# A change to a kernel

A Trainium2 kernel in raw Bass. Each change is traced through the code before it is run; then its result is given, and at the end why.

## The inputs

From the reference program:

~~~python
D_MODEL = 1024
BATCH = 1
SEQ = 512
DEPTH = 1
GRID_W = 64
CTX_LEN = 256
MIX_WIDTH = D_MODEL
RWKV_WIDTH = MIX_WIDTH // 2
HEAD_SIZE = 64
RWKV_HEADS = RWKV_WIDTH // HEAD_SIZE
FNET_WIDTH = MIX_WIDTH - RWKV_WIDTH
FNET_GROUPS = 8
FNET_GROUP_W = FNET_WIDTH // FNET_GROUPS
DECAY_LORA = 64
ICLR_LORA = 64
GATE_LORA = 128
N_DIR = 2
SHIFT_WIDTH = 3 * RWKV_WIDTH + N_DIR * (DECAY_LORA + ICLR_LORA + GATE_LORA)
IN_WIDTH = SHIFT_WIDTH + FNET_WIDTH
N_EXPERTS = 32
TOP_K = 4
D_FF = D_MODEL
SWIGLU_LIMIT = 7.0
SWIGLU_ALPHA = 1.702
EXPERT_BLOCK = 128
DEEPNORM_ALPHA = (2.0 * DEPTH) ** 0.25
DEEPNORM_BETA = (8.0 * DEPTH) ** -0.25
LN_EPS = 1e-5
GN_EPS = 64e-5
DEPTH_2 = 2
HEAD_DIM = 64
Q_BLOCK = 128
ROPE_THETA = 10000.0
EPS = 1e-6
NSA_HEADS = 8
NSA_KV_GROUPS = 2
NSA_CMP_LEN = 32
NSA_CMP_STRIDE = 16
NSA_CMP_HIDDEN = 128
NSA_SEL_LEN = 64
NSA_SEL_TOPK = 16
NSA_WINDOW = 512
FORCE_SCORE = 1e9
NSA_WIDTH = NSA_HEADS * HEAD_DIM
NSA_KV_WIDTH = NSA_KV_GROUPS * HEAD_DIM
def setup_inputs(seed=0):
    out = dict(first_inputs(seed))
    for name, value in second_inputs(seed + 1).items():
        if name != "x":
            out[name + "_2"] = value
    return out
def setup_inputs(seed=0):
    import zlib
    import numpy as np
    out = dict(_drawn_inputs(seed))
    spreads = {}
    factors = {'c_ctx': 2.88,
     'b_ada': 3.591,
     'w2_decay': 8.0,
     'a0': 3.39,
     'a2_iclr': 3.948,
     'r_k': 7.457,
     'k_k': 5.135,
     'k_a': 5.708,
     'gn_g': 8.0,
     'gn_b': 8.0,
     'b_fno': 8.0,
     'b_router': 8.0,
     'b1': 8.0,
     'b2': 8.0,
     'norm_g_2': 3.075,
     'mem_norm_g_2': 8.0,
     'nsa_q_norm_2': 8.0,
     'nsa_k_norm_2': 8.0,
     'cmp_pe_k_2': 8.0,
     'cmp_pe_v_2': 4.24,
     'fox_q_norm_2': 8.0,
     'fox_k_norm_2': 8.0,
     'mem_q_norm_2': 8.0,
     'mem_k_norm_2': 8.0}
    for name, (base, spread) in spreads.items():
        noise = np.random.default_rng([zlib.crc32(name.encode()), seed]).standard_normal(out[name].shape)
        drawn = base * np.exp(spread * noise) if base else spread * noise
        out[name] = __import__('jax').numpy.asarray(drawn.astype(out[name].dtype))
    for name, factor in factors.items():
        out[name] = (out[name] * factor).astype(out[name].dtype)
    return out
~~~

## The kernel

This version passes the check below. Parts that the changes do not touch are left out, as marked.

~~~python
from contextlib import ExitStack, contextmanager
import numpy as np
import concourse.bass as bass
from concourse import mybir
F32 = mybir.dt.float32
F32R = mybir.dt.float32r
I32 = mybir.dt.int32
U32 = mybir.dt.uint32
ALU = mybir.AluOpType
ACT = mybir.ActivationFunctionType
AX_X = mybir.AxisListType.X
P = 128
# ... lines 13 to 41 left out
              ((896, 1024), (1152, 1280), (1280, 1304), (3352, 3360)), ((2840, 3352),))
ROW_PLACE = ((0, 0), (0, 512), (0, 1024), (0, 1536), (0, 2048), (1, 0), (1, 288))
SILU_PIECES = ((1304, 1816), (3360, 3872), (4384, 4896))
NCMP = 31
RING = 20
LATE_SLOTS = 4
EARLY = 9
RING_AT = 229344 - RING * 8192
MAXB = 64
def constants():
    p = np.arange(P)[:, None]
    f = np.arange(P)[None, :]
    same = (p // CH) == (f // CH)
    small = {
        "ident": p == f,
        "upto": p <= f,
        "before": p < f,
        "ones": np.ones((P, P)),
        "iota": np.broadcast_to(f, (P, P)),
        "causal": np.where(f <= p, 0.0, NEG),
        "edges": np.broadcast_to(64.0 * np.arange(1, 9)[None, :], (P, 8)),
        "token": P * np.arange(TT)[None, :] + p - SEQ,
        "lane": 2 * (SEQ + p % 64) + p // 64,
        "headrow": (p % 32) == np.arange(8)[None, :],
        "halves": (p // 64) == (f // 64),
        "eye32": (p % E) == np.arange(E)[None, :],
        "tie": np.broadcast_to(np.arange(E)[None, :] / 64.0, (P, E)),
        "turn": np.broadcast_to((23 * np.arange(E) % E)[None, :], (P, E)),
    }
    lane, step = p % CH, np.arange(CH)[None, :]
    mixing = {
        "headones": same,
        "dirs": np.concatenate([lane < step, lane <= step, lane > step, lane >= step], 1),
        "restart": np.broadcast_to(np.arange(ALLT) % CH != 0, (P, ALLT)),
        "eye2": lane == step,
        "row0": np.broadcast_to(p % 32 == 0, (P, P)),
    }
    for b in (1, 2, 4, 8, 16, 32):
        pair = (lane // (2 * b)) == (step // (2 * b))
        low = pair & ((lane // b) % 2 == 1) & ((step // b) % 2 == 0)
        up = pair & ((lane // b) % 2 == 0) & ((step // b) % 2 == 1)
        mixing[f"near{b}"] = np.concatenate([low, up], 1)
        mixing[f"turned{b}"] = np.concatenate([up, low], 1)
    t = np.arange(SEQ)
    n = np.arange(32)
    ok = (n[None, :] < NCMP) & (n[None, :] * 16 + 31 <= t[:, None])
    def rows(a):
        return a.reshape(TT, P, -1).transpose(1, 0, 2).reshape(P, -1)
    small["cmpok"] = rows(ok)
    small["cmpadd"] = rows(np.where(ok, 0.0, NEG))
    half = 32
    ang = t[:, None].astype(np.float32) * (np.float32(10000.0) ** (-np.arange(half, dtype=np.float32) / half))
    small["cos"] = rows(np.cos(ang))
    small["sin"] = rows(np.sin(ang))
    k = 2 * np.pi * ((t[:, None] * t[None, :]) % SEQ) / SEQ
    j = np.arange(CH)
    q = 2 * np.pi * ((j[:, None] * j[None, :]) % CH) / CH
    norm = 1.0 / np.sqrt(SEQ * CH)
    big = {
        "dftc": rows(np.cos(k)),
        "dfts": rows(np.sin(k)),
        "chc": np.kron(np.eye(2), np.cos(q) * norm),
        "chs": np.kron(np.eye(2), -np.sin(q) * norm),
    }
    common = sum(a.shape[1] for a in small.values())
    small.update(mixing)
    def pack(tables):
        at, where, parts = 0, {}, []
        for name, a in tables.items():
            a = np.asarray(a, np.float32)
            where[name] = (at, a.shape[1])
            at += a.shape[1]
            parts.append(a)
        return np.ascontiguousarray(np.concatenate(parts, 1)), where
    return pack(small), pack(big), common
(SMALL, SMALL_AT), (BIG, BIG_AT), COMMON = constants()
class Chain:
    def __init__(self, eng, sem):
        self.eng, self.sem, self.n = eng, sem, 0
    def __call__(self, ins):
# ... lines 122 to 136 stand in the diff
    shape[axis] = n
    return ap.to_broadcast(shape)
def turn(nc, bank, ident, groups):
    with stage(nc, "turned", "evac_v", "evac_a") as (block, turned, evac_v, evac_a):
        @block.tensor
        def _(pe):
            for g, (srcs, _) in enumerate(groups):
                if g >= 4:
                    pe.wait_ge(evac_v if g % 2 == 0 else evac_a, (g - 4) // 2 + 1)
                at = 0
                for s in srcs:
                    n, m = s.shape[0], s.shape[1]
                    last = pe.transpose(bank[g % 4][0:m, at:at + n], s, ident[0:n, 0:n])
                    at += n
                last.then_inc(turned, 1)
        def copies(eng, g):
            dst = groups[g][1]
            return dst, bank[g % 4][0:dst.shape[0], 0:dst.size() // dst.shape[0]]
        @block.vector
        def _(dve):
            for g in range(0, len(groups), 2):
                dve.wait_ge(turned, g + 1)
                dst, src = copies(dve, g)
                dve.tensor_copy(dst, src if dst.ndim == 2 else src.rearrange("p (a b) -> p a b", a=dst.shape[1])).then_inc(evac_v, 1)
        @block.scalar
        def _(act):
            for g in range(1, len(groups), 2):
                act.wait_ge(turned, g + 1)
                dst, src = copies(act, g)
                act.activation(dst, src if dst.ndim == 2 else src.rearrange("p (a b) -> p a b", a=dst.shape[1]), ACT.Copy).then_inc(evac_a, 1)
def front(nc, A, ps, T, Q, ring, first_weights, H, spill):
    S = T["s"]
    nq = 4
    ada_names = [f"ada_in{i}" for i in range(len(ring))]
    with stage(nc, *ada_names, "lat_in", "ctx_in", "tab_in", "col_in", "ln_in", "c_in", "w_first", "sig_ready", "wide_ready", "prod", "part_out",
               "cols", "mapped", "sel_ready", "var_ready", "root_ready", "scaled", "turned", "turned_out", "normed", "spilled", "hi_done", "lo_done",
               "dve_step", "pool_step") as sems:
        block, ada_in = sems[0], sems[1:1 + len(ring)]
        (lat_in, ctx_in, tab_in, col_in, ln_in, c_in, w_first, sig_ready, wide_ready, prod, part_out, cols, mapped, sel_ready, var_ready,
         root_ready, scaled, turned, turned_out, normed, spilled, hi_done, lo_done, dve_step, pool_step) = sems[1 + len(ring):]
        w = A["w_ada"][0].rearrange("(k p) n -> p k n", p=P)
        x = T["xn"]
        mv = Q["stats"][:, 0:2 * TA].rearrange("p (t s) -> p t s", s=2)
        six = Q["stats"][:, 16:16 + 12 * TA].rearrange("p (t h s) -> p t h s", h=2, s=6)
        T_BANKS = (5, 6, 7)
        groups = [(t, h) for t in range(TA) for h in range(2)]
        jobs = [(0, k) for k in range(KD)] + [(1, k) for k in range(KD)]
        def rows_at(v, k):
            return Q["latT"][:, k, :] if v == 0 else Q["ctxT"][:, k, :]
        def result(v, k, which):
            return H[("lat_", "ctx_")[v] + which][:, k, :]
        @block.sync
        def _(sp):
            sp.dma_start(x[:, 0:TT, :], A["x"][0].rearrange("(t p) d -> p t d", p=P)).then_inc(lat_in, 16)
            sp.dma_start(x[:, TT:TA, :], A["ctx"][0].rearrange("(t p) d -> p t d", p=P)).then_inc(ctx_in, 16)
            for n in range(nq):
                if n >= len(ring):
                    sp.wait_ge(prod, n - len(ring) + 1)
                sp.dma_start(ring[n % len(ring)][:, :, :], w[:, :, n * 512:(n + 1) * 512]).then_inc(ada_in[n % len(ring)], 16)
            first_w = A["w_in"][0].rearrange("(k p) n -> p k n", p=P)
            for i, to in enumerate(first_weights):
                sp.dma_start(to, first_w[:, :, i * 256:(i + 1) * 256]).then_inc(w_first, 16)
            sp.wait_ge(normed, TT)
            sp.dma_start(spill[:, 0:4096].rearrange("p (t d) -> p t d", t=TT), x[:, 0:TT, :]).then_inc(spilled, 16)
            sp.wait_ge(w_first, 16 * len(first_weights))
            sp.wait_ge(spilled, 16)
        @block.scalar
        def _(act):
            act.dma_start(Q["c2"][:, 0:KD], A["c"][0].rearrange("(k p) -> p k", p=P)).then_inc(c_in, 16)
            act.dma_start(Q["c2"][:, KD:2 * KD], A["c_ctx"].rearrange("(k p) -> p k", p=P)).then_inc(c_in, 16)
            act.dma_start(T["small"][:, :], A["small"][:, 0:COMMON]).then_inc(tab_in, 16)
            act.dma_start(Q["col"][:, 0:16], A["b_ada"][0, 0:2 * D].rearrange("(k p) -> p k", p=P)).then_inc(col_in, 16)
            act.dma_start(Q["col"][:, 16:24], A["ln0_b"].rearrange("(k p) -> p k", p=P)).then_inc(col_in, 16)
            act.dma_start(Q["col"][:, 24:32], A["ln0_g"].rearrange("(k p) -> p k", p=P)).then_inc(col_in, 16)
            act.dma_start(Q["gain"][:, :], A["ln0_g"].partition_broadcast(P)).then_inc(ln_in, 16)
            act.dma_start(Q["bias"][:, :], A["ln0_b"].partition_broadcast(P)).then_inc(ln_in, 16)
            act.wait_ge(c_in, 32)
            act.activation(Q["csig"][:, :], Q["c2"][:, :], ACT.Sigmoid).then_inc(sig_ready, 1)
            for v, ts in enumerate((slice(0, TT), slice(TT, TA))):
                act.wait_ge(var_ready, v + 1)
# ... lines 217 to 297 left out
        def _(pe):
            def strips(n):
                pe.wait_ge(ada_in[n % len(ring)], 16 * (n // len(ring) + 1))
# ... lines 301 to 348 left out
def project_in(nc, A, bank, T, H, ring, whi, wlo, F):
# ... lines 350 to 352 left out
    with stage(nc, *names, "mu_in", "mu_ready", "lat", "ctx", "padded", "kept", "dve_step", "padded_used", "shift_done", "squashed", "w_hi", "w_lo",
               "wf_zeroed", "tab_in", "par_in", "mix_in") as sems:
        block, w_in = sems[0], sems[1:1 + nb]
        mu_in, mu_ready, lat, ctx, padded, kept, dve_step, padded_used, shift_done, squashed, w_hi, w_lo, wf_zeroed, tab_in, par_in, mix_in = sems[1 + nb:]
# ... lines 357 to 468 left out
def load_head(sp, A, rows, weights, l, c, memt, landed):
    sp.dma_start(rows[:, :, :], memt[l]).then_inc(landed, 16)
# ... lines 471 to 473 left out
def head_rows(pe, ps, bank, rows, weights, m):
    for k in range(KD):
        mm = pe.matmul(ps[:, bank, m * 256:(m + 1) * 256], rows[:, k, m * P:(m + 1) * P], weights[:, k, :, :].rearrange("p s d -> p (s d)"),
# ... lines 477 to 481 left out
def rwkv_prepare(nc, A, ps, T, W, c, memt, kvrows, kv1_in):
    S = T["s"]
# ... lines 484 to 487 left out
    with stage(nc, "low", "sig", "sq_in", "sumsq", "capped", "root", "inverse", "spread", "exp_in", "exps", "rk_ready", "rk_sum",
# ... lines 489 to 500 left out
        def _(sp):
            if c == 0:
                load_head(sp, A, W["memT1"], W["wkv1"], 1, 0, memt, kv1_in)
# ... lines 504 to 507 left out
        def _(pe):
# ... lines 509 to 534 left out
            pe.wait_ge(kv1_in, 48 * (c + 1))
# ... lines 536 to 636 left out
    S = T["s"]
# ... lines 638 to 903 left out
def load_modulation(sp, A, W, c, ada_in):
    w = A["w_ada"][0].rearrange("(k p) n -> p k n", p=P)
    for q in range(2):
        at = (4 + 2 * c + q) * 512
        for half in range(2):
            sp.dma_start(W["ada"][2 * q + half], w[:, 4 * half:4 * half + 4, at:at + 512]).then_inc(ada_in, 16)
    at = (4 + 2 * c) * 512
    sp.dma_start(W["adab"][:, :], A["b_ada"][:, at:at + 1024]).then_inc(ada_in, 16)
def rwkv_scan(nc, A, ps, T, W, c, memt, kv0_in, ada_in):
# ... lines 913 to 916 left out
    with stage(nc, "zeroed", "moved0", "moved1", "state0", "state1", "seen", "added", "based") as (
# ... lines 918 to 920 left out
        def _(sp):
            load_head(sp, A, W["memT0"], W["wkv0"], 0, c, memt, kv0_in)
            load_modulation(sp, A, W, c, ada_in)
        @block.gpsimd
        def _(pool):
# ... lines 926 to 931 left out
            rows = W["base"][:, :].rearrange("p (g s) -> p g s", s=P)
            pool.tensor_tensor(rows, rows, bc(T["gnb"][:, c * P:(c + 1) * P], 1, 8), ALU.add).then_inc(based, 1)
# ... lines 934 to 969 left out
def rwkv_output(nc, A, ps, T, W, c, memt, kvrows, kv0_in, kv1_in, ada_in, mods, mods_kept):
    S = T["s"]
    with stage(nc, "gates", "var_in", "root", "rw", "turned", "dve_step", "act_step", "kv_prod", "kv_out", "kv_kept", "ada_prod", "part_out", "ada_sum",
# ... lines 973 to 977 left out
        def _(sp):
            if c < 3:
                load_head(sp, A, W["memT1"], W["wkv1"], 1, c + 1, memt, kv1_in)
# ... lines 981 to 983 left out
            sp.dma_start(mods[:, c * 1024:(c + 1) * 1024], W["modrow"][:, :]).then_inc(mods_kept, 16)
            sp.wait_ge(kv_kept, 32)
        @block.tensor
        def _(pe):
# ... lines 988 to 992 left out
            pe.wait_ge(kv0_in, 48 * (c + 1))
            head_rows(pe, ps, 4, W["memT0"], W["wkv0"], 0)
            head_rows(pe, ps, 4, W["memT0"], W["wkv0"], 1).then_inc(kv_prod, 1)
            pe.wait_ge(ada_in, 80 * (c + 1))
# ... lines 997 to 1010 left out
        def _(act):
# ... lines 1012 to 1019 left out
            if c:
                act.wait_ge(mods_kept, 16 * c)
# ... lines 1022 to 1129 left out
def mix_out(nc, A, ps, T, spill, H, K, N, kvrows, mods, mods_kept):
    S = T["s"]
    with stage(nc, "w_in0", "w_in1", "w_in2", "w_in3", "x_in", "gate_in", "mod_in", "row_hi", "row_lo", "hi_done", "lo_done", "prod", "dve_step", "pool_step",
               "kv_in", "kv_mean", "kv_root") as sems:
        block, w_in, (x_in, gate_in, mod_in, row_hi, row_lo, hi_done, lo_done, prod, dve_step, pool_step, kv_in, kv_mean, kv_root) = sems[0], sems[1:5], sems[5:]
# ... lines 1135 to 1138 left out
        def _(sp):
# ... lines 1140 to 1145 left out
            sp.wait_ge(mods_kept, 64)
# ... lines 1147 to 1216 left out
def settle(nc, A, ps, T, R, M, N, sums, rows_in, raw_in, stored, kmt):
    S = T["s"]
# ... lines 1219 to 1222 left out
    with stage(nc, "b_in", "var_ready", "root_ready", "scaled", "normed", "taken", "h_ready", "kept", "saved", "turned", "ht_out", "high", "pool_step",
               "in_", "logit", "logit_out", "top", "e4", "sel", "gated", "rank", "gt_turned", "gt_out", "listed", "list_prod", "dve_step",
               "kt", "kt_out", "kt_saved", "zeroed", "spare") as (
            block, b_in, var_ready, root_ready, scaled, normed, taken, h_ready, kept, saved, turned, ht_out, high, pool_step,
            in_, logit, logit_out, top, e4, sel, gated, rank, gt_turned, gt_out, listed, list_prod, dve_step,
            kt, kt_out, kt_saved, zeroed, spare):
        @block.sync
        def _(sp):
# ... lines 1231 to 1235 left out
            for g in range(EARLY):
                sp.dma_start(M["raw"][:, (g + LATE_SLOTS) % RING, :, :], piece_source(A, g // 12, g % 12)).then_inc(raw_in[g], 16)
# ... lines 1238 to 1306 left out
        def _(act):
# ... lines 1308 to 1315 left out
            for t in range(TT):
# ... lines 1317 to 1319 left out
                act.dma_start(rows_in[t * P:(t + 1) * P, :], h[:, t, :]).then_inc(stored, 16)
# ... lines 1321 to 1330 left out
            act.wait_ge(top, 1)
# ... lines 1332 to 1338 left out
        def _(dve):
# ... lines 1340 to 1356 left out
            dve.tensor_tensor(T["g4"][:, :, :], R["m8"][:, :, 0:TOPK], bc(R["m8"][:, :, 0], 2, TOPK), ALU.subtract).then_inc(top, 1)
# ... lines 1358 to 1388 left out
            done(dve.tensor_tensor(place, bc(S("turn"), 2, E), bc(key, 1, E), ALU.is_equal))
# ... lines 1390 to 1404 left out
            dve.wait_ge(stored, 16 * TT)
# ... lines 1406 to 1426 left out
def experts(nc, A, ps, T, R, M, raw_in, stored, gathered, rows_in, sums, mods, last_in):
    S = T["s"]
    NP, NS, EU = 12, RING, RING // int(np.gcd(RING, 12))
# ... lines 1430 to 1433 left out
    with stage(nc, "used", "indexed", "picked", "bias_done", "turned", "x_out", "biased", "mixed", "sig", "acted", "at", "at_out",
# ... lines 1435 to 1437 left out
        def counter(eng, name, first=0):
            r = eng.alloc_register(name)
            eng.reg_mov(r, first)
            return r, lambda top=MAXB - 1: eng.snap(r, min_val=first, max_val=top)
# ... lines 1442 to 1446 left out
        def _(sp):
            r, now = counter(sp, "sp_blocks")
            def reload(e, j, count):
                sp.reg_add(r, r, blocks_of(sp, e))
                w = now(MAXB)
                for s in range(count):
# ... lines 1453 to 1456 left out
                    sp.dma_start(M["raw"][:, (slot + LATE_SLOTS) % RING, :, :], piece_source(A, source, ahead % NP)).then_inc(raw_in[slot], 16)
            sp.wait_ge(gathered, 16)
            for g in range(EARLY, NS):
                if g == NP:
                    source = expert_at(sp, 1)
                sp.dma_start(M["raw"][:, (g + LATE_SLOTS) % RING, :, :], piece_source(A, 0 if g < NP else source, g % NP)).then_inc(raw_in[g], 16)
# ... lines 1463 to 1471 left out
        def _(pool):
            r, now = counter(pool, "pool_blocks")
            def gather(w):
                pool.wait_ge(stored, 16 * TT)
                pool.wait_ge(indexed, w + 1)
                pool.indirect_dma_start(M["xrow"][:, :], None, rows_in.rearrange("t (h d) -> (t h) d", h=2), bass.IndirectOffsetOnAxis(ap=M["index"][:, :], axis=0)).then_inc(gathered, 16)
# ... lines 1478 to 1518 left out
            scatter(w, last_in)
        @block.tensor
        def _(pe):
# ... lines 1522 to 1526 left out
            def turn_rows(w):
                pe.wait_ge(gathered, w * 16 + 16)
                for k in range(KD // 2):
                    for half, rows in enumerate((slice(0, HT), slice(HT, P))):
                        o, x, eye = ps[:, TURNED + half, k * HT:(k + 1) * HT], M["xrow"][rows, k * P:(k + 1) * P], S("ident")[rows, rows]
# ... lines 1532 to 1538 left out
            def expert(i, j):
                e = i * EU + j
                with pe.Fori(0, blocks_of(pe, e)) as _:
                    w = now()
                    def piece(s):
                        slot, turn_no = (NP * j + s) % NS, (NP * j + s) // NS
                        pe.wait_ge(raw_in[slot], i * (16 * EU * NP // NS) + (16 * turn_no + 16))
                        for k in range(2):
                            kk = 2 * (s % 4) + k
                            for h in range(2):
# ... lines 1549 to 1553 left out
                                mm = pe.matmul(o, x, M["raw"][:, (slot + LATE_SLOTS) % RING, k, h * 512:(h + 1) * 512], start=(s >= 8 and kk == 0), stop=(kk == 7))
# ... lines 1555 to 1654 left out
def combine(nc, A, ps, T, x, G, rows, sums, mods, last_in):
    with stage(nc, "par_in", "b2_in", "biased", "var_ready", "root_ready", "dve_step") as (
            block, par_in, b2_in, biased, var_ready, root_ready, dve_step):
        @block.sync
        def _(sp):
# ... lines 1660 to 1664 left out
            sp.wait_ge(last_in, 16)
            for t in range(TT):
                sp.dma_start(x[:, t, :], sums[t * P:(t + 1) * P, :]).then_inc(rows[t], 16)
# ... lines 1668 to 1683 left out
        def _(dve):
# ... lines 1685 to 1687 left out
            def add_rows(t):
                dve.wait_ge(rows[t], 16)
# ... lines 1690 to 1708 left out
def project_z(nc, A, l, ps, T, L, x, X, ss, Z, silu, sg, sq, r, hi_t, lo_t, raw, hi, lo):
    S = T["s"]
# ... lines 1711 to 1726 left out
    with stage(nc, *[f"raw_in{i}" for i in range(nr)], "hi_done", "lo_done", "used", "prod", "prod_out", "sig", "silu_out", "mean_in", "root", "dve_step",
               "gain_in", "rest_in", "sums", "row_mean", "row_root", "h_ready", "h_turned", "row_hi", "row_lo") as sems:
        block, raw_in, rest = sems[0], sems[1:1 + nr], sems[1 + nr:]
# ... lines 1730 to 1734 left out
        def _(sp):
            sp.dma_start(X["ng"][:, :], A["norm_g_2"][l].partition_broadcast(P)).then_inc(gain_in, 16)
            for q in range(count):
# ... lines 1738 to 1744 left out
                for a, b in pieces[n]:
                    sp.dma_start(raw[q % nr][:, :, to:to + b - a], w[:, step * part:step * part + step, a:b]).then_inc(raw_in[q % nr], 16)
# ... lines 1747 to 1791 left out
        def _(act):
            def high(q):
                act.wait_ge(raw_in[q % nr], landed[q])
# ... lines 1795 to 1920 left out
def compressed(nc, ps, T, L, Z, r, loads):
    S = T["s"]
# ... lines 1923 to 1925 left out
    with stage(nc, "pe_t", "pe_out", "blk", "hid", "sg", "silu", "hid_t", "hid_out", "two", "two_out", "k_mean", "k_root", "k_normed", "kc_t", "kc_out",
# ... lines 1927 to 1936 left out
        def _(pe):
# ... lines 1938 to 1940 left out
            for l in range(32):
                pe.wait_ge(blk, 2 + 2 * (l // 16))
                for i in range(2):
                    for g, rows in enumerate(groups):
                        at = 32 * (2 * i + g)
                        last = pe.matmul(ps[at:at + 32, 1, 0:P], Z["blk"][rows, i, l, :], L["cw1"](i, l)[rows, :], start=(l == 0), stop=(l == 31))
# ... lines 1947 to 2029 left out
def attention(nc, ps, T, Z, units, outs, loads=()):
    S = T["s"]
    NB = 3
    with stage(nc, "scores", "top", "expd", "normed", "pt", "pt_out", "pv", "o_out", "dve_step", "loaded") as (
            block, scores, top, expd, normed, pt, pt_out, pv, o_out, dve_step, loaded):
# ... lines 2035 to 2091 left out
        def _(act):
            def exponentials(i):
                u = units[i]
                act.wait_ge(top, i + 1)
# ... lines 2096 to 2112 left out
        def _(dve):
            done = Chain(dve, dve_step)
            def maximum(i):
# ... lines 2116 to 2118 left out
                dve.tensor_scalar(Z["nm"][:, i % 4, :], Z["mx"][:, i % 4, :], -1.0, None, ALU.mult).then_inc(top, 1)
# ... lines 2120 to 2140 left out
def turn_and_forget(nc, ps, bank, T, Z, L, groups):
    S = T["s"]
    F_BANK = 4
    with stage(nc, "turned", "evac_v", "evac_a", "eased", "sq", "logf", "cum", "blank", "cum_out", "low_out", "dve_step") as (
# ... lines 2145 to 2147 left out
        rows = ((0, 0), (64, 0), (0, 1), (64, 1))
# ... lines 2149 to 2171 left out
        def _(act):
# ... lines 2173 to 2188 left out
            for at, sign in rows:
# ... lines 2190 to 2194 left out
        def _(dve):
# ... lines 2196 to 2215 left out
            for at, sign in rows:
# ... lines 2217 to 2225 left out
def finish(nc, A, ps, T, U, l, x, oT, raw, hi, lo):
# ... lines 2227 to 2235 left out
    with stage(nc, *[f"raw_in{i}" for i in range(nr)], "hi_done", "lo_done", "used", "gates", "branch", "sg", "mul", "o_hi", "o_lo", "summed",
               "u_turned", "u_hi", "u_lo", "out_used", "out_prod", "out_added", "dve_step") as sems:
        block, raw_in, rest = sems[0], sems[1:1 + nr], sems[1 + nr:]
        (hi_done, lo_done, used, gates, branch, sg, mul, o_hi, o_lo, summed, u_turned, u_hi, u_lo, out_used, out_prod, out_added, dve_step) = rest
        @block.sync
        def _(sp):
            for q in range(ahead, every):
# ... lines 2243 to 2247 left out
                if q >= count:
                    n, part = (q - count) // 2, (q - count) % 2
                    src = A["w_out_2"][l].rearrange("(k p) n -> p k n", p=P)[:, 4 * part:4 * part + 4, n * 512:(n + 1) * 512]
                    sp.dma_start(to, src).then_inc(raw_in[q % nr], 16)
# ... lines 2252 to 2255 left out
                elif b == 0:
                    for g in range(2):
                        half = A[names[0]][l].rearrange("(g r d) n -> g d r n", g=2, r=4)[g][:, :, n * 512:(n + 1) * 512]
                        sp.dma_start(to[g * HS:(g + 1) * HS, :, :], half).then_inc(raw_in[q % nr], 16)
# ... lines 2260 to 2262 left out
                sp.dma_start(to, src).then_inc(raw_in[q % nr], 16)
# ... lines 2264 to 2331 left out
        def _(act):
            def high(q):
                if q >= ahead:
                    act.wait_ge(raw_in[q % nr], landed[q])
# ... lines 2336 to 2440 left out
def program(nc, A, out):
# ... lines 2442 to 2448 left out
    with ExitStack() as top:
        def sb(ctx, name, shape, dt=F32):
            return ctx.enter_context(nc.sbuf_tensor(name, shape, dt))
        top.enter_context(nc.allow_non_contiguous_dma(reason="vectors of a few thousand elements, channel by partition"))
        psum = top.enter_context(nc.psum_tensor("ps", [P, 8, 512], F32))
# ... lines 2454 to 2456 left out
        T["small"] = sb(top, "small", [P, COMMON])
# ... lines 2458 to 2461 left out
        last_in = top.enter_context(nc.semaphore("last_rows_added"))
        gathered = top.enter_context(nc.semaphore("rows_gathered"))
        kv0_in = top.enter_context(nc.semaphore("kv0_landed"))
        kv1_in = top.enter_context(nc.semaphore("kv1_landed"))
        ada_in = top.enter_context(nc.semaphore("late_ada_landed"))
        mods_kept = top.enter_context(nc.semaphore("late_modulation_kept"))
        rows = [top.enter_context(nc.semaphore(f"rows_back{i}")) for i in range(TT)]
        T["onerow"] = sb(top, "onerow", [1, P])
        T["memrs"] = sb(top, "memrs", [P, 2])
        ident = T["s"]("ident")
        N = {"stats": sb(top, "stats1", [P, 96]), "minus": sb(top, "minus1", [P, TT])}
# ... lines 2473 to 2476 left out
        with ExitStack() as mix:
# ... lines 2478 to 2481 left out
            with ExitStack() as mt:
# ... lines 2483 to 2491 left out
                with ExitStack() as ft:
                    fT_at = nc.sbuf_base
                    T["fT"] = sb(ft, "fT", [P, FN // P, SEQ])
                    T["xn"] = sb(ft, "xn", [P, TA, D])
                    spare = T["xn"][:, :, :].rearrange("p t d -> p (t d)")
                    nbig = BIG.shape[1]
                    B = {"tab": spare[:, 0:nbig], "bf": spare[:, nbig:nbig + 4],
                         "wf": spare[:, nbig + 4:nbig + 4 + 4 * P].rearrange("p (j e) -> p j e", e=P)}
                    T["b"] = lambda n: B["tab"][:, BIG_AT[n][0]:BIG_AT[n][0] + BIG_AT[n][1]]
                    with ExitStack() as one:
                        early_at = nc.sbuf_base
                        early_w = sb(one, "early_w", [P, 3, KD, 256])
                        ring_in = [early_w[:, i, :, :] for i in range(3)]
                        H = {"ctx_lo": sb(one, "h_ctx_lo", [P, KD, CTX], F32R)[:, :, :],
                             "lat_hi": sb(one, "h_lat_hi", [P, KD, SEQ], F32R)[:, :, :], "ctx_hi": sb(one, "h_ctx_hi", [P, KD, CTX], F32R)[:, :, :],
                             "lat_lo": nc.alloc_sbuf_tensor_at("h_lat_lo", [P, KD, SEQ], F32R, offset=mix_at)[:, :, :]}
                        with ExitStack() as s:
                            Q = {n: sb(s, "fr_" + n, shape) for n, shape in {
                                "latT": [P, KD, SEQ], "part": [P, 2, 512], "stats": [P, 96], "c2": [P, 2 * KD], "csig": [P, 2 * KD], "col": [P, 32],
                                "map": [P, 2 * KD, 2], "gb": [P, KD, 2], "sel": [P, 2]}.items()}
                            for n, shape, at in (("ctxT", [P, KD, CTX], fT_at), ("gain", [P, D], w2_at), ("bias", [P, D], w2_at + 4096),
                                                 ("h", [P, 2, 512], gng_at)):
                                Q[n] = nc.alloc_sbuf_tensor_at("fr_" + n, shape, F32, offset=at)
                            mt_flat = T["mT"][:, :, :].rearrange("p a b -> p (a b)")
                            ring = [mt_flat[:, i * 4096:(i + 1) * 4096].rearrange("p (k n) -> p k n", k=KD) for i in range(3)]
                            front(nc, A, ps, T, Q, ring, ring_in, H, spill)
                        with ExitStack() as s:
                            whi = [sb(s, f"w_hi{i}", [P, KD, P], F32R)[:, :, :] for i in range(2)]
                            wlo = [nc.alloc_sbuf_tensor_at(f"w_lo{i}", [P, KD, 256], F32R, offset=early_at + 8192 * i)[:, :, :] for i in range(3)]
                            T["mu"] = sb(s, "mu", [P, 4, SHIFT // P])
                            T["padg"] = [sb(s, f"padg{i}", [P, GRID_H + 2, GRID_W + 2]) for i in range(2)]
                            T["padc"] = [sb(s, f"padc{i}", [P, CTX + 2]) for i in range(2)]
                            T["nbr"] = sb(s, "nbr", [P, 2 * SEQ + CTX])
                            project_in(nc, A, bank, T, H, ring_in, whi, wlo, B)
                    with ExitStack() as s:
                        B["f12"] = sb(s, "f12", [P, 2, TT, FN])
                        B["spec"] = sb(s, "spec", [P, 4, SEQ])
                        Y = {n: sb(s, "four_" + n, shape) for n, shape in {"mem": [P, 2, D], "sq": [P, 2, D], "memT": [P, LAYERS, KD, CTX],
                                                                           "mg": [P, LAYERS, KD]}.items()}
                        fourier(nc, A, ps, T, B, Y, memt)
                with ExitStack() as s:
                    W, start_of = {}, {}
                    for n, shape in {
                        "ar": [P, 2, TA, 2, P], "bt": [P, 2, ALLT], "kt": [P, 2, ALLT],
                        "vrow": [P, TA, P], "arow": [P, 2, TA, P], "brow": [P, 2, TA, P], "krow": [P, 2, TA, P],
                        "qt": [P, 2, TT, P], "gt": [P, 2, NCH, HS], "hp": [P, 2, NCH, HS], "yr": [P, TT, 2, P],
                        "pc": [P, 2, NCH], "tot": [P, 2, NCH], "bon": [P, 16]}.items():
                        start_of[n] = nc.sbuf_base
                        W[n] = sb(s, "cur_" + n, shape)
                    for l, at in ((0, start_of["arow"]), (1, start_of["qt"])):
                        W[f"memT{l}"] = nc.alloc_sbuf_tensor_at(f"kv_memT{l}", [P, KD, CTX], F32, offset=at)
                        W[f"wkv{l}"] = nc.alloc_sbuf_tensor_at(f"kv_w{l}", [P, KD, 2, P], F32, offset=at + 8192)
                    W["modrow"] = sb(s, "cur_modrow", [1, 1024])
                    keys = nc.alloc_sbuf_tensor_at("late_ada", [P, 3, 4, 512], F32, offset=start_of["ar"])
                    W["kvout1"] = nc.alloc_sbuf_tensor_at("kv_out1", [P, 2, 2 * P], F32, offset=start_of["yr"])
                    for c in range(4):
                        with ExitStack() as q:
                            for n, shape in {"lw": [P, 2, ALLT], "a": [P, 2, ALLT], "ci": [P, 2, ALLT],
                                             "e1": [P, 2, ALLT], "kd": [P, 2, ALLT], "kk": [P, ALLT], "t0": [P, ALLT], "inv": [P, 2 * TA],
                                             "rk": [P, 2, SEQ]}.items():
                                W[n] = sb(q, f"prep{c}_" + n, shape)
                            rwkv_prepare(nc, A, ps, T, W, c, memt, kvrows, kv1_in)
                        with ExitStack() as q:
                            for n, shape in {"m": [P, 3, 8, 256], "xy": [P, 3, 2, 512], "xt": [P, 3, 512]}.items():
                                W[n] = sb(q, f"unit{c}_" + n, shape)
                            rwkv_chunks(nc, ps, T, W)
                        with ExitStack() as q:
                            for n, shape in {"states": [P, 2, NCH, HS], "base": [P, 1024], "mean": [P, 16], "var": [P, 16], "big": [P, 1024],
                                             "rw": [P, TT, P], "kvout0": [P, 2, 2 * P], "ada3": [P, 4, 512],
                                             "part": [P, 2, 512], "adab": [1, 1024]}.items():
                                W[n] = sb(q, f"out{c}_" + n, shape)
                            W["ada"] = [keys[:, i, :, :] for i in range(3)] + [W["ada3"][:, :, :]]
                            rwkv_scan(nc, A, ps, T, W, c, memt, kv0_in, ada_in)
                            rwkv_output(nc, A, ps, T, W, c, memt, kvrows, kv0_in, kv1_in, ada_in, mods, mods_kept)
            with ExitStack() as s:
                H = {n: sb(s, "mix_" + n, [P, KD, SEQ], F32R) for n in ("hi", "lo")}
                raw_at = nc.sbuf_base
                K = {"raw": [sb(s, f"o_raw{i}", [P, 4, 512]) for i in range(4)],
                     "lo": [nc.alloc_sbuf_tensor_at(f"o_lo{i}", [P, 4, 512], F32R, offset=raw_at + 8192 * i) for i in range(4)],
                     "hi": [sb(s, f"o_hi{i}", [P, 4, 512], F32R) for i in range(4)]}
                for n, shape in {"g1": [P, D], "both": [P, D], "gated": [P, 2, 512], "mkg": [P, LAYERS, P], "kr": [P, 16]}.items():
# ... lines 2573 to 2585 stand in the diff
                M = {"raw": nc.alloc_sbuf_tensor_at("raw", [P, RING, 2, D], F32, offset=RING_AT), "b12": sb(moe, "ex_b12", [P, D], F32R),
                     "none": sb(moe, "ex_none", [P, 1], U32), "yrow": yrow, "to": to}
                with ExitStack() as s:
                    N["hrow"] = x
                    N["b1r"] = sb(s, "b1r", [P, D])
                    N["kmT"] = sb(s, "st_kmT", [P, LAYERS * 1024])
                    for n, shape in {"wr": [P, KD, E], "br": [1, E], "lg": [P, TT, E], "m8": [P, TT, 8], "i4f": [P, TT, TOPK], "sum4": [P, TT],
                                     "sel": [P, TT, E], "gates": [P, TT, E], "eq": [P, TT * TOPK, E], "part": [P, TT * TOPK, E],
                                     "first": [P, E], "key": [P, E], "place": [P, E, E], "pairs": [P, E, E], "rank": [P, TT * TOPK], "blk": [P, TT * TOPK], "low": [P, TT * TOPK], "over": [P, E, 8], "nblk": [P, E],
                                     "who": [P, TT * TOPK, 64]}.items():
                        R[n] = sb(s, "rt_" + n, shape)
                    R["i8"] = sb(s, "rt_i8", [P, TT, 8], U32)
                    settle(nc, A, ps, T, R, M, N, sums, rows_in, raw_in, stored, kmt)
                with ExitStack() as s:
                    for n, shape in {"arow": [P, 2, 256], "gl": [P, 2, 2, 256], "xrow": [P, 512], "xT": [P, KD, 64], "aT": [P, KD, 64]}.items():
                        M[n] = sb(s, "ex_" + n, shape)
                    M["pick"] = sb(s, "ex_pick", [P, P], F32R)
                    M["index"] = sb(s, "ex_index", [P, 1], U32)
                    M["gcol"] = sb(s, "ex_gcol", [P, 1])
# ... lines 2605 to 2613 stand in the diff
                combine(nc, A, ps, T, x, G, rows, sums, mods, last_in)
        T["mask"] = sb(top, "mask", [P, 2, P], F32R)
        T["headrow"] = sb(top, "headrow", [P, 8], F32R)
        with stage(nc, "copied") as (block, copied):
            @block.vector
            def _(dve):
                dve.tensor_copy(T["mask"][:, 0, :], ident).then_inc(copied, 1)
# ... lines 2621 to 2632 stand in the diff
    with ExitStack() as lay:
        L = {n: sb(lay, "ly_" + n, shape) for n, shape in {
            "qg": [P, HS], "kg": [P, 3, HS], "fqg": [P, HS], "fkg": [P, HS], "mqg": [P, P], "fb": [P, 8]}.items()}
        hh, hl = sb(lay, "hh", [P, KD, SEQ], F32R), sb(lay, "hl", [P, KD, SEQ], F32R)
        oT = sb(lay, "oT", [P, 12, SEQ])
        ss = sb(lay, "ss", [P, 4])
        r = sb(lay, "headr", [P, 100])
        with ExitStack() as zs:
            zb = sb(zs, "zb", [P, TT, 800])
            silu = sb(zs, "silu", [P, 12, SEQ])
            Z = {"zb": zb, "gate": sb(zs, "gate", [P, TT, 24])}
            early_at = nc.sbuf_base + 5120 * 4
            za = Z["za"] = sb(zs, "za", [P, TT, 2560])
            spare = za[:, :, :].rearrange("p t n -> p (t n)")
            with ExitStack() as s:
                X = {n: sb(s, "in_" + n, shape) for n, shape in {"h": [P, TT, D], "ng": [P, D], "tmp": [P, D]}.items()}
                zring = split_ring(s, sb, "z", oT, 2, 3)
                del zring[0][5:]
                sq = silu[:, 8:12, :].rearrange("p a b -> p (a b)")
                project_z(nc, A, l, ps, T, L, x, X, ss, Z, silu, oT[:, 10:12, :], sq, r, hh, hl, *zring)
            for n in ("qT", "fqT", "fkT", "mqT"):
                Z[n] = sb(zs, n, [P, 4, SEQ])
            for i, n in enumerate(("kcT", "vcT", "ksT", "kwT")):
                Z[n] = oT[:, 8 + i, :]
            groups = []
            for n, a in (("fqT", 1024), ("fkT", 1536), ("mqT", 2048), ("qT", 0)):
                groups += tiles4(Z[n], lambda t, c, a=a: za[:, t, a + c * P:a + (c + 1) * P], 4, TT)
            for n, a in (("vcT", 512), ("kcT", 640), ("ksT", 768), ("kwT", 896)):
                groups.append(([za[:, t, a:a + P] for t in range(TT)], Z[n][:, :]))
            Z["p"] = spare[:, 0:3072].rearrange("p (i x n) -> p i x n", i=3, x=2)
            Z["pT"] = spare[:, 3072:5120].rearrange("p (i x n) -> p i x n", i=2, x=2)
            cw1b = spare[:, 5120:9216].rearrange("p (l h) -> p l h", h=P)
            L["cw2"] = sb(zs, "cw2", [P, 2, HS])
            L["pe"] = sb(zs, "pe", [32, 2, 2, HS])
            late = sb(zs, "late", [P, 2048])
            kmT = late[:, 0:1024].rearrange("p (h t) -> p h t", h=4)
            vm = late[:, 1024:2048].rearrange("p (m n) -> p m n", m=2)
            halves = [oT[:, 0:4, :].rearrange("p a b -> p (a b)").rearrange("p (l h) -> p l h", h=P), late[:, :].rearrange("p (l h) -> p l h", h=P)]
            L["cw1"] = lambda i, l: cw1b[:, l, :] if i else halves[l // 16][:, l % 16, :]
            loads = []
            for i, name in enumerate("kv"):
                for g in range(2):
                    w1 = A[f"cmp_w1_{name}_2"][l].rearrange("(l d) h -> d l h", d=HS)
                    for part in range(2):
                        to = cw1b[:, 16 * part:16 * part + 16, :] if i else halves[part][:, :, :]
                        loads.append((to[g * HS:(g + 1) * HS, :, :], w1[:, 16 * part:16 * part + 16, :]))
                    loads.append((L["pe"][:, i, g, :], A[f"cmp_pe_{name}_2"][l]))
                loads.append((L["cw2"][:, i, :], A[f"cmp_w2_{name}_2"][l]))
            def common(s, tag):
                for n, shape in {"nm": [P, 4, 2], "mx": [P, 4, 2], "sum": [P, 4, 2],
                                 "rs": [P, 4, 2]}.items():
                    Z[n] = sb(s, f"{tag}_{n}", shape)
            def masked(i):
                return T["mask"][:, 0, :], T["mask"][:, 1, :], i * P, (i + 1) * P
            def result(j, chunk, first=()):
                return {"first": first, "from": ps[:, 6 + j % 2, :], "to": oT[:, chunk, :], "silu": silu[:, chunk, :]}
            with ExitStack() as fox:
                Z["lf"] = sb(fox, "lf", [P, 2, TT, 8])
                Z["cc"] = sb(fox, "cc", [P, 2, SEQ], F32R)
                turn_and_forget(nc, ps, bank, T, Z, L, groups)
                common(fox, "fox")
                units, outs = [], []
                for c in range(4):
                    outs.append(result(c, 4 + c))
                    for i in range(TT):
                        n = (i + 1) * P
                        unit = {"n": n, "gate": None, "out": c, "joint": None, "lanes": []}
                        for side in range(2):
                            at, h = slice(HS * side, HS * side + HS), 2 * c + side
                            pick = T["headrow"][at, h:h + 1]
                            unit["lanes"].append({
                                "q": Z["fqT"][at, c, i * P:n], "k": Z["fkT"][at, c, 0:n],
                                "extra": [(Z["cc"][at, 0, i * P:n], pick.to_broadcast([HS, n]), 0, n),
                                          (pick.to_broadcast([HS, P]), Z["cc"][at, 1, 0:n], 0, n), masked(i)],
                                "v": [zb[:, kb, 288 + h * HS:288 + (h + 1) * HS] for kb in range(i + 1)],
                                "o": ps[at, 6 + c % 2, i * P:n], "start": True, "stop": True})
                        units.append(unit)
                attention(nc, ps, T, Z, units, outs, loads)
            with ExitStack() as nsa:
                Z["cpT"] = sb(nsa, "cpT", [P, 2, SEQ])
                Z["vc"] = sb(nsa, "vc", [P, P])
                with ExitStack() as s:
# ... lines 2715 to 2744 left out
        with ExitStack() as s:
# ... lines 2746 to 2777 left out
~~~

## The check

Each version is built for the chip and then run in the instruction-level simulator with its race detector on. The run must end, and the outputs must be finite and agree with the reference within bounds. A version can fail by a data race, a semaphore race, a deadlock, NaN or inf, wrong values, a read of memory that it has not written, or a refusal by the build. The simulator fills memory that was never written with NaN and refuses most reads of bytes that still belong to an earlier tile.

## Change 1, to the kernel above

~~~diff
--- before.py
+++ after.py
@@ -122,15 +122,23 @@
         ins.then_inc(self.sem, 1)
         self.n += 1
         self.eng.wait_ge(self.sem, self.n)
+LEFT = {"keep": ExitStack(), "sems": [], "turn": 0}
 @contextmanager
 def stage(nc, *names):
-    with ExitStack() as keep:
-        sems = [keep.enter_context(nc.semaphore(n)) for n in names]
-        with nc.Block() as block:
-            yield (block, *sems)
-        for s in sems:
-            nc.sync.sem_clear(s)
-        nc.all_engine_barrier()
+    keep = ExitStack()
+    sems = [keep.enter_context(nc.semaphore(f"{n}_{LEFT['turn']}")) for n in names]
+    for s in LEFT["sems"]:
+        nc.gpsimd.sem_clear(s)
+    with nc.Block() as block:
+        yield (block, *sems)
+    LEFT["keep"].close()
+    LEFT["keep"], LEFT["sems"], LEFT["turn"] = keep, sems, 1 - LEFT["turn"]
+def settle_stages(nc):
+    for s in LEFT["sems"]:
+        nc.gpsimd.sem_clear(s)
+    nc.all_engine_barrier()
+    LEFT["keep"].close()
+    LEFT["keep"], LEFT["sems"] = ExitStack(), []
 def bc(ap, axis, n):
     ap = ap.unsqueeze(axis)
     shape = list(ap.shape)
@@ -2573,13 +2581,13 @@
                     N[n] = sb(s, "mo_" + n, shape)
                 mix_out(nc, A, ps, T, spill, H, K, N, kvrows, mods, mods_kept)
         x = sb(top, "x", [P, TT, D])
+        raw_in = [top.enter_context(nc.semaphore(f"raw_in{i}")) for i in range(RING)]
+        stored = top.enter_context(nc.semaphore("rows_stored"))
         with ExitStack() as route:
             T["g4"] = sb(route, "g4", [P, TT, TOPK])
             T["gT"] = sb(route, "gT", [P, P])
             yrow, to = sb(route, "ex_yrow", [P, 512]), sb(route, "ex_to", [P, 1], U32)
             with ExitStack() as moe:
-                raw_in = [moe.enter_context(nc.semaphore(f"raw_in{i}")) for i in range(RING)]
-                stored = moe.enter_context(nc.semaphore("rows_stored"))
                 R = {"nblki": sb(moe, "nblki", [P, E], I32), "order": sb(moe, "order", [P, E], I32), "list": sb(moe, "list", [P, MAXB + 3], U32), "shares": sb(moe, "shares", [P, MAXB + 2])}
                 for i, n in enumerate(("slot", "share", "where")):
                     R[n] = x[:, i, :].rearrange("p (j s) -> p j s", s=64)
@@ -2605,9 +2613,6 @@
                     M["ready"] = sb(s, "ex_ready", [P, 1], U32)
                     M["gate"] = sb(s, "ex_gate", [P, 512])
                     experts(nc, A, ps, T, R, M, raw_in, stored, gathered, rows_in, sums, mods, last_in)
-                for sem in raw_in + [stored]:
-                    nc.sync.sem_clear(sem)
-                nc.all_engine_barrier()
             with ExitStack() as s:
                 G = {n: sb(s, "c_" + n, shape) for n, shape in {"extra": [P, TT, D], "gate": [P, D], "gain": [P, D], "bias": [P, D], "b2": [P, D],
                                                                 "stats": [P, 96]}.items()}
@@ -2621,12 +2626,14 @@
                 dve.tensor_copy(T["mask"][:, 1, :], T["s"]("causal")).then_inc(copied, 1)
                 dve.tensor_copy(T["headrow"][:, :], T["s"]("headrow")).then_inc(copied, 1)
                 dve.wait_ge(copied, 3)
+        settle_stages(nc)
         with nc.Fori(0, LAYERS) as l:
             layer(nc, A, ps, bank, T, x, l, sb, kvrows, kmt)
+            settle_stages(nc)
         load_stage(nc, [(out[0].rearrange("(t p) d -> p t d", p=P), x[:, :, :])])
-        for sem in [gathered, last_in, kv0_in, kv1_in, ada_in, mods_kept] + rows:
+        for sem in [gathered, last_in, kv0_in, kv1_in, ada_in, mods_kept, stored] + raw_in + rows:
             nc.gpsimd.sem_clear(sem)
-        nc.all_engine_barrier()
+        settle_stages(nc)
 def layer(nc, A, ps, bank, T, x, l, sb, kvrows, kmt):
     S = T["s"]
     ident = S("ident")
~~~

### Trace

1. The diff, in order.
 - `LEFT` holds an ExitStack, a semaphore list and a turn bit.
 - `stage` names its semaphores `f"{n}_{LEFT['turn']}"`, clears the previous stage's set on gpsimd before its own Block, and after its Block closes the previous set and stores its own. The clear on sync and the barrier at stage end are gone.
 - `settle_stages` is new: it clears the stored set on gpsimd, runs a barrier and releases the set.
 - `raw_in` (RING = 20 semaphores) and `stored` move from `moe` to `top`.
 - The clear of these 21 after `experts`, and its barrier, are removed.
 - `settle_stages(nc)` is added before the layer loop and at the end of its body.
 - At the end, `stored` and `raw_in` join the cleared list, and `settle_stages` replaces the last barrier.
 - No SBUF shape, PSUM bank or tensor index changes.

2. First trips of `stage`. Call the stages 0, 1, 2 and their sets S0, S1, S2.
 - Stage 0: allocate S0 (suffix 0); `LEFT["sems"]` is empty, so no clear. Block 0 runs. The empty stack closes; S0 is stored; turn = 1.
 - Stage 1: allocate S1 (suffix 1) while S0 is still held, so no number is shared. gpsimd clears S0. Block 1 runs on S1. Then S0 is released and S1 stored; turn = 0.
 - Stage 2: allocate S2 (suffix 0), possibly on S0's numbers. gpsimd clears S1. Block 2 runs.
 A middle stage N does the same: it possibly uses the numbers of N-2, cleared at the start of N-1.

3. Is the clear of S0 ordered after every wait and increment of S0? The removed barrier stood after the clears, so it never protected them. In the passing version `nc.sync.sem_clear(s)` came directly after the Block. Take `turn_and_forget`: its Block has only tensor, vector and scalar bodies. Its final `.then_inc(evac_v, 1)` has no later wait in the stage, yet sync cleared `evac_v` next. That could only be ordered if the Block's end joins sync, which has no body here, with vector, and vector's work is complete. The new clear stands at the same point of program order, on gpsimd. A join that includes a body-less sync is the only mechanism the printed code relies on, and nothing in it singles out sync. The internals of the Block's end are not printed, so this stays an inference from the old clears.

4. Is the clear of S0 ordered before stage 2 uses the same numbers? The gpsimd clears precede gpsimd's part of Block 1 in its own stream, and gpsimd reaches the end of Block 1 after them. The other engines enter Block 2 only after that join. Clears are sequencer operations; the Trainium skill's PSUM page warns that a sequencer increment does not signal completion of earlier engine work. Here what must be complete is the clear itself, not engine work, so the warning does not bite. During Block 1 the other engines may run ahead of the clears, but they touch only S1 and `top` semaphores. Each wait thus sees one generation of increments.

5. Does data between stages lose its order? Stage N+1 reads what stage N wrote, such as the copies of `turn_and_forget`, whose last increments nobody waits on. The removed barrier also stood here. By step 3 the Block's end must already follow those increments, since the old clear depended on it. An engine-attached increment fires on instruction completion, as the PSUM page states, so the writes are complete too. DMAs issued by sync or scalar are different: a join of engines does not wait for their data in flight. Those that outlive a stage carry `top` semaphores (`kv0_in`, `kv1_in`, `ada_in`, `mods_kept`, `raw_in`), and their waits, such as `pe.wait_ge(kv0_in, 48 * (c + 1))`, are unchanged. A DMA counted by a stage semaphore needed its wait inside the stage before, because of the immediate clear; `front` shows this with `sp.wait_ge(spilled, 16)`.

6. Does `raw_in` collide by number or name? It is allocated after `mix_out`, while `mix_out`'s set is still held. It may receive numbers from the stage before, which were cleared at the start of `mix_out` and joined by its Block. The first increments are in `settle`, after that join, so `raw_in[g]` starts at 0. Names: `project_z` and `finish` use `raw_in{i}`, now with a suffix (`raw_in3_0`), while the `top` names are `raw_in3`. The suffix keeps them apart even though the `top` ones now live through the layers. Two adjacent stages with the same name, such as `dve_step`, differ in suffix.

7. Release order. Previously semaphores left in last-in, first-out order; now S0 is released while the later S1 is held, and `raw_in` is allocated above a set that leaves earlier. Would the allocator hand out a held number? With a pool of free numbers it would not; with a stack pointer it could. The printed lines show `nc.semaphore` only as a context manager, and the Trainium skill does not say. This is the remaining doubt about the builder and cannot be turned into a finding.

8. Count against the 256 semaphores on the core, of which some are reserved. `settle` names 2 + 31 = 33 or so. The `experts` list is partly left out; taking about 35 for it gives 68 for the pair. The printed `top` ones are 20 + 1 + 6 + 4 = 31. In the layers, `project_z` has 23 plus its ring and `compressed` a similar number. `front` has 28 and `project_in` 16 plus its ring. All pairs stay near 100, below 256.

9. The layer loop. The body is traced once. If the `copied` set were still stored on entry, the first stage of the body would clear it on each pass, and without `settle_stages` at the body's end the last stage's set would go uncleared on the back edge. `settle_stages(nc)` before the loop empties `LEFT`, so the first stage in the body emits no clears and may take any free number, all at 0. Stages inside clear each other in turn. At the body's end `settle_stages` clears the last set, and its barrier joins all engines before the back edge. The penultimate set was cleared before the last Block. On pass 2 every number used in the body is therefore 0, the same as on pass 1. `turn` is a build-time value and does not matter at run time.

10. The removed block after `experts`. Its 21 clears served numbers about to be released at `moe`'s exit. Those numbers now stay held until `top` closes, and the printed waits on `raw_in` and `stored` lie in `settle` and `experts`, where they run from zero once. Nothing waits on them in the layers. Its barrier: `combine` overwrites expert buffers in SBUF, but the Block of `experts` has ended, and `sp.wait_ge(last_in, 16)` covers the last scatter as before.

11. The end. The last DMA goes through `load_stage`, whose body is left out. After it gpsimd clears `gathered`, `last_in` and the others as before, plus `stored` and the 20 `raw_in`. `settle_stages` then clears the set left over and runs the barrier before `top` closes. Every semaphore is zero again, and `LEFT` is empty for another build. `sem_clear` on gpsimd was already used at this place, so the instruction is legal on that engine.

12. Weighing. No memory hazard, stale count or missing clear was found. The riskiest new access is the gpsimd clear of the previous set, running beside the current Block. It is closed by the allocation of the new set before `LEFT["keep"].close()`, and by the join at the end of the current Block, which keeps reuse one stage away. What remains open is release out of order in the allocator and whether gpsimd takes part in every Block's join. The forecast is that the version passes.

Verdict before the run: it passes the check (chance of passing: 83 in 100).

### Result

The version passed the check. It also gave the right result on a Trainium2 chip.

## Why change 1 passed

A near version failed with a data race:

~~~text
RaceCondition: Single-core race (core 0)
WRITE(c_gate) without proper synchronization with prior op WRITE(ex_ready) which is Pool instruction #410, but this WRITE is only synchronized with Pool instructions through #409. The current op is SDMA packets on HWDGE queue of SP (qSPDynamicHW) engines 0,1,2,3,4,5,6,7,8,9,10,11,12,13,14,15 (#517 on engine 0).
Prior Instruction I-12257 :  PL TensorTensor wait:S[y_out_1]>=R[Pool_tmp_12253] out=[dt.uint32@ex_ready_set:[[1, 128], [1, 1]]] in=[dt.uint32@ex_none_set:[[1, 128], [1, 1]], dt.uint32@ex_none_set:[[1, 128], [1, 1]]] op=AluOpType.add 
[cut]
~~~

From that version to this one:

~~~diff
--- before.py
+++ after.py
@@ -130,5 +130,5 @@
     for s in LEFT["sems"]:
         nc.gpsimd.sem_clear(s)
-    with nc.Block(no_gpsimd_drain=True) as block:
+    with nc.Block() as block:
         yield (block, *sems)
     LEFT["keep"].close()
~~~

The riskiest place is the hand-over from `experts` to `combine`. Change 1 removes the `nc.all_engine_barrier()` at the end of `stage` and the one after `experts`, so only the end of `with nc.Block() as block:` separates a stage's last Pool write from the next stage's accesses.

The near version opened the block with `no_gpsimd_drain=True`. Its message names Pool instruction #410, a TensorTensor add that writes `ex_ready`, and an SP DMA that writes `c_gate`, synchronized with Pool only through #409. `ex_ready` is allocated in the inner stack of `experts`, and `c_gate` in the stack opened after it, so they can share bytes. The wait `sp.wait_ge(last_in, 16)` stands before the row loads. The line that issues the `c_gate` load is left out, but the message shows that nothing ordered it after #410.

The one differing line restores the default Block, whose end includes Pool's drain, so #410 is finished before SP enters `combine`. The rule that an undrained Block does not order Pool's last writes comes from the message and the option's name. The PSUM page agrees that a drain waits for the engine to go fully idle. The semaphore sets hold because the new set is allocated before `LEFT["keep"].close()`, and each cleared set has a Block end, or the barrier in `settle_stages`, before reuse.

The trace in hindsight. The forecast was right. Steps 3 and 5 decided it: with the barrier gone, the Block's end must join all engines with their work complete. They inferred this from the old clears, which left gpsimd's part open.

Step 8 is false in three places. "2 + 31 = 33 or so": `settle` prints 31 names. "`project_z` has 23 plus its ring": it prints 19. "All pairs stay near 100": `front` and `project_in` make 28 + 16 = 44 plus a ring. The count still stays below the 256 on the core, of which some are reserved.

Step 10 leaned on `sp.wait_ge(last_in, 16)` for the scatter; the `ex_ready` write rests on the Block end that it also named. Steps 8 and 11 used left-out lines, and step 7 left the allocator open. The pass settles that doubt and gpsimd's part in the join for this kernel.

To carry over. When barriers between raw Bass stages are removed and SBUF is reused across them, check that the Block's end still drains every engine, Pool included, before the next stage's DMAs write the reused bytes.
